# A change to a kernel

A Trainium2 kernel in Tile. Each change is traced through the code before it is run; then its result is given, and at the end why.

## The inputs

From the reference program:

~~~python
D_MODEL = 2048
BATCH = 1
SEQ = 256
DEPTH = 1
CHUNK = 64
Q_BLOCK = 128
PLE_DIM = 256
EPS = 1e-6
DN_HEADS = 8
DN_HEAD_DIM = 128
DN_WIDTH = DN_HEADS * DN_HEAD_DIM
CONV_K = 4
MLA_HEADS = 8
MLA_NOPE = 128
MLA_ROPE = 64
MLA_V = 128
KV_RANK = 512
MLA_WIDTH = MLA_HEADS * MLA_V
ROPE_BASE = 10000.0
D_FF = 4 * D_MODEL
IN_SIZES = (DN_WIDTH, DN_WIDTH, DN_WIDTH, DN_WIDTH, DN_HEADS, DN_HEADS,
            MLA_HEADS * (MLA_NOPE + MLA_ROPE), KV_RANK, MLA_ROPE, D_MODEL, D_MODEL)
D_IN = sum(IN_SIZES)
kernel_name = "hybrid_gdn_mla_parallel_block"
_drawn_inputs = setup_inputs
def setup_inputs(seed: int = 0) -> dict:
    key = jax.random.key(seed)
    ks = iter(jax.random.split(key, 40))
    f32 = jnp.float32
    def nrm(shape, fan_in):
        return jax.random.normal(next(ks), shape, f32) * (fan_in ** -0.5)
    def gain(n):
        return 1.0 + 0.02 * jax.random.normal(next(ks), (DEPTH, n), f32)
    x = jax.random.normal(next(ks), (BATCH, SEQ, D_MODEL), f32)
    p = jax.random.normal(next(ks), (DEPTH, BATCH, SEQ, PLE_DIM), f32)
    offset = jax.random.randint(next(ks), (BATCH,), 0, 4096, dtype=jnp.int32)
    positions = offset[:, None] + jnp.arange(SEQ, dtype=jnp.int32)[None, :]
    dt = jnp.exp(jax.random.uniform(next(ks), (DEPTH, DN_HEADS), f32,
                                    minval=math.log(1e-3), maxval=math.log(0.1)))
    dt_bias = dt + jnp.log(-jnp.expm1(-dt))
    a_log = jnp.log(jax.random.uniform(next(ks), (DEPTH, DN_HEADS), f32, minval=1.0, maxval=16.0))
    return {
        "x": x,
        "p": p,
        "positions": positions,
        "mix_norm": gain(D_MODEL),
        "w_in": nrm((DEPTH, D_MODEL, D_IN), D_MODEL),
        "conv_w": nrm((DEPTH, CONV_K, 3 * DN_WIDTH), CONV_K),
        "dt_bias": dt_bias,
        "a_log": a_log,
        "dn_out_norm": gain(DN_HEAD_DIM),
        "ckv_norm": gain(KV_RANK),
        "w_kv_up": nrm((DEPTH, KV_RANK, MLA_HEADS * (MLA_NOPE + MLA_V)), KV_RANK),
        "q_nope_norm": gain(MLA_NOPE),
        "q_rope_norm": gain(MLA_ROPE),
        "k_nope_norm": gain(MLA_NOPE),
        "k_rope_norm": gain(MLA_ROPE),
        "w_branch_a": nrm((DEPTH, DN_WIDTH, D_MODEL), DN_WIDTH),
        "w_branch_b": nrm((DEPTH, MLA_WIDTH, D_MODEL), MLA_WIDTH),
        "w_out": nrm((DEPTH, D_MODEL, D_MODEL), D_MODEL),
        "mlp_norm": gain(D_MODEL),
        "w_mlp_up": nrm((DEPTH, D_MODEL, D_FF), D_MODEL),
        "w_mlp_down": nrm((DEPTH, D_FF, D_MODEL), D_FF),
        "ple_norm": gain(D_MODEL),
        "w_ple_gate": nrm((DEPTH, D_MODEL, D_MODEL), D_MODEL),
        "w_ple": nrm((DEPTH, PLE_DIM, D_MODEL), PLE_DIM),
    }
def setup_inputs(seed=0):
    import zlib
    import numpy as np
    out = dict(_drawn_inputs(seed))
    spreads = {}
    factors = {'mix_norm': 4.806,
     'dn_out_norm': 21.584,
     'ckv_norm': 31.628,
     'q_nope_norm': 30.144,
     'q_rope_norm': 49.169,
     'k_nope_norm': 30.826,
     'k_rope_norm': 45.279,
     'mlp_norm': 13.577,
     'ple_norm': 200.0,
     'w_ple_gate': 23.128,
     'p': 8.0,
     'w_ple': 8.0}
    for name, (base, spread) in spreads.items():
        noise = np.random.default_rng([zlib.crc32(name.encode()), seed]).standard_normal(out[name].shape)
        drawn = base * np.exp(spread * noise) if base else spread * noise
        out[name] = __import__('jax').numpy.asarray(drawn.astype(out[name].dtype))
    for name, factor in factors.items():
        out[name] = (out[name] * factor).astype(out[name].dtype)
    return out
~~~

## The kernel

This version passes the check below. Parts that the changes do not touch are left out, as marked.

~~~python
from contextlib import ExitStack
import numpy as np
import concourse.bass as bass
import concourse.tile as tile
from concourse import mybir
from concourse._compat import with_exitstack
F32 = mybir.dt.float32
F32R = mybir.dt.float32r
I32 = mybir.dt.int32
AF = mybir.ActivationFunctionType
ALU = mybir.AluOpType
AX = mybir.AxisListType
PSUM = bass.MemoryType.PSUM
P = 128
T = 256
NT = 2
D = 2048
KD = D // P
EPS = 1e-6
# ... lines 20 to 25 left out
C_K = 1024
C_V = 2048
C_Z = 3072
C_B = 4096
C_MQ = 4112
C_CKV = 5648
C_KR = 6160
C_GA = 6224
C_GB = 8272
LEVELS = (1, 2, 4, 8, 16, 32, 64)
NPIECE = 5
# ... lines 37 to 39 left out
def _constants():
    i = np.arange(P)
    row, col = i[:, None], i[None, :]
    cols, at, n = [], {}, 0
    def put(name, a):
        nonlocal n
        a = np.broadcast_to(np.asarray(a, np.float32), (P, a.shape[-1]))
        at[name] = (n, n + a.shape[-1])
        n += a.shape[-1]
        cols.append(a)
    put("ident", np.eye(P))
    put("c_mid", ((row >= 64) & (row <= col)) * 1.0 - ((col < row) & (row < 64)) * 1.0)
    put("c_from", (row <= col) * 1.0)
    put("c_to", (row > col) * 1.0)
    put("cap", np.where(col >= row, 0.0, -BIG))
    put("blk", np.where((row < 64) & (col >= 64), -BIG, 0.0))
# ... lines 56 to 61 stand in the diff
    pieces, left = [], 1.0 / (2.0 * np.pi)
    for _ in range(NPIECE):
        c = float(_round12(left))
        pieces.append(c)
        left -= c
    put("turn", np.array(pieces)[None])
    return np.ascontiguousarray(np.concatenate(cols, axis=1), np.float32), at
CST, AT = _constants()
@with_exitstack
def hybrid_block(ctx: ExitStack, tc: tile.TileContext, a, dbg=None):
# ... lines 72 to 74 left out
    w_in = a["w_in"][0]
    cpool = ctx.enter_context(tc.tile_pool(name="cpool", bufs=1))
    wpool = ctx.enter_context(tc.tile_pool(name="wpool", bufs=1))
    lpool = ctx.enter_context(tc.tile_pool(name="lpool", bufs=1))
# ... lines 79 to 111 stand in the diff
        nc.gpsimd.dma_start(grow[r0 : r0 + n, :], a[name][0].rearrange("(r p) -> r p", p=P))
# ... lines 113 to 119 stand in the diff
    nc.gpsimd.dma_start(hw[:, 0:8], a["a_log"][0].partition_broadcast(P))
    nc.gpsimd.dma_start(hw[:, 8:16], a["dt_bias"][0].partition_broadcast(P))
    nc.gpsimd.dma_start(rg[:, 0, :], a["q_rope_norm"][0].partition_broadcast(P))
    nc.gpsimd.dma_start(rg[:, 1, :], a["k_rope_norm"][0].partition_broadcast(P))
    posi = cpool.tile([P, NT], I32, name="posi")
    with nc.allow_non_contiguous_dma(reason="256 positions"):
# ... lines 126 to 136 stand in the diff
    def rsqrt(src, n, mul, add, name, post=None):
        v = small(n, f"{name}v")
        nc.vector.tensor_scalar(v, src, float(mul), float(add), ALU.mult, ALU.add)
        h = small(n, f"{name}h", I32)
        nc.vector.tensor_scalar(h, v.bitcast(I32), 1, None, ALU.logical_shift_right)
        y = small(n, f"{name}y")
        nc.vector.tensor_scalar(y.bitcast(I32), h, -1.0, float(0x5F3759DF), ALU.mult, ALU.add)
        for it in range(3):
            u = small(n, f"{name}u")
            nc.vector.scalar_tensor_tensor(u, y, -0.5, y, ALU.mult, ALU.mult)
            nc.vector.tensor_tensor(u, u, v, ALU.mult)
            y2 = small(n, f"{name}y")
            nc.vector.scalar_tensor_tensor(y2, u, 1.5, y, ALU.add, ALU.mult)
            y = y2
        if post is not None:
            y2 = small(n, f"{name}y")
            nc.vector.tensor_scalar(y2, y, float(post), None, ALU.mult)
            y = y2
        return y
    def split(hi, lo, src, scale=None):
        if scale is None:
            nc.scalar.copy(hi, src)
            nc.vector.tensor_tensor(lo, src, hi.bitcast(F32), ALU.subtract)
# ... lines 160 to 166 stand in the diff
                for tb in range(NT):
                    nc.tensor.transpose(
                        tp[:, k * T + tb * P : k * T + (tb + 1) * P],
                        src[:, tb, (2 * j + k) * P : (2 * j + k + 1) * P],
                        ident,
                    )
            if scales is None:
                split(hi[:, 2 * j : 2 * j + 2, :].rearrange("p a b -> p (a b)"),
                      lo[:, 2 * j : 2 * j + 2, :].rearrange("p a b -> p (a b)"), tp)
            else:
# ... lines 177 to 190 stand in the diff
            self.tiles[n] = (hi, lo)
# ... lines 192 to 215 stand in the diff
        def load(i):
            g, k = steps[i]
            t = wpool.tile([P, 2, 512], F32, tag="raw", name=f"raw{i}", bufs=RAW_BUFS)
# ... lines 219 to 226 left out
        def cut(i):
            g, k = steps[i]
            t = raws.pop(i)[:, :, : g.n]
            hi = wpool.tile([P, 2, 512], F32R, tag="whi", name=f"whi{i}", bufs=SPLIT_BUFS)
            lo = wpool.tile([P, 2, 512], F32R, tag="wlo", name=f"wlo{i}", bufs=SPLIT_BUFS)
            split(hi[:, :, : g.n], lo[:, :, : g.n], t)
            parts[i] = (hi, lo)
# ... lines 234 to 245 stand in the diff
                if g.before:
                    g.before()
                ps = [psA.tile([P, 512], F32, tag="mm", name=f"ps{i}_{tb}") for tb in range(NT)]
# ... lines 249 to 254 stand in the diff
                        nc.tensor.matmul(
# ... lines 256 to 264 stand in the diff
    def total_rsqrt(ss, name):
        tot = small(NT, f"{name}t")
        nc.vector.tensor_reduce(tot, ss, AX.X, ALU.add)
# ... lines 268 to 285 stand in the diff
        posf = small(NT, "posf")
        nc.vector.tensor_copy(posf, posi)
        ang = small(64, "ang")
        for tb in range(NT):
            nc.vector.tensor_scalar(ang[:, tb * 32 : (tb + 1) * 32], C("inv"),
                                    posf[:, tb : tb + 1], None, ALU.mult)
        yield
        a1 = small(64, "ang1", F32R)
# ... lines 294 to 300 stand in the diff
                C("turn").unsqueeze(2).to_broadcast([P, NPIECE, 64]), ALU.mult)
# ... lines 302 to 308 stand in the diff
        f = small(64, "turnf")
        nc.vector.tensor_reduce(f, prod.rearrange("p a b c -> p c (a b)"), AX.X, ALU.add)
        for i, off in enumerate((0.25, 0.0)):
            g_ = small(64, "turng")
# ... lines 313 to 320 left out
    def rope(dst, src, tb, nh, name):
# ... lines 322 to 330 left out
        t4 = mid(f"rt4{name}", shape=(P, nh, 32), tag="ropet", bufs=4)
        nc.vector.tensor_tensor(t3, x2, cos, ALU.mult)
        nc.vector.tensor_tensor(t4, x1, sin, ALU.mult)
        nc.vector.tensor_tensor(dst[:, :, 32:64], t3, t4, ALU.add)
# ... lines 335 to 353 stand in the diff
            nc.vector.tensor_scalar(ab[:, tb, :], ps[tb][:, 0:16], rxc[tb], None, ALU.mult)
            nc.vector.tensor_scalar(kr[:, tb, :], ps[tb][:, 16:80], rxc[tb], None, ALU.mult)
        def work():
            yield from rotary_tables()
            ss = small(NT, "krs")
            for tb in range(NT):
                squares_n(kr[:, tb, :], ss[:, tb : tb + 1], ROPE, f"kr{tb}")
            r = rsqrt(ss, NT, 1.0 / ROPE, EPS, "rkr")
            yield
            kd = mid("krd", shape=(P, NT, ROPE), tag="krd", bufs=1)
            for tb in range(NT):
                nc.vector.scalar_tensor_tensor(kr[:, tb, :], kr[:, tb, :], r[:, tb : tb + 1],
                                               rg[:, 1, :], ALU.mult, ALU.mult)
                rope(kd[:, tb, :].unsqueeze(1), kr[:, tb, :].unsqueeze(1), tb, 1, f"k{tb}")
            yield
            tp = bank("tp_kr")
# ... lines 370 to 378 stand in the diff
    def evac_mq(g, ps):
        q = big(f"mq{g}", shape=(P, NT, 2, QW))
        for tb in range(NT):
            nc.scalar.activation(q[:, tb].rearrange("p a b -> p (a b)"), ps[tb], AF.Copy, scale=rxc[tb])
        def work():
            ss = small(8, "mqs")
# ... lines 385 to 403 left out
            for tb in range(NT):
                for e in range(2):
                    nc.tensor.transpose(tn[:, e * T + tb * P : e * T + (tb + 1) * P], q[:, tb, e, 0:HD], ident)
                    nc.tensor.transpose(tr[:ROPE, e * T + tb * P : e * T + (tb + 1) * P], rot[:, tb, e, :], ident)
            mla["qn"][g] = mid(f"qnT{g}")
            nc.scalar.activation(mla["qn"][g], tn, AF.Copy, scale=gain("q_nope_norm"))
# ... lines 410 to 417 stand in the diff
        mla["v"][g] = v
        ss = small(4, "kns")
        for tb in range(NT):
# ... lines 421 to 423 left out
        def work():
            for tb in range(NT):
                for e in range(2):
                    squares_n(kn[:, tb, e, :], ss[:, 2 * tb + e : 2 * tb + e + 1], HD, f"kn{g}{tb}{e}")
            r = rsqrt(ss, 4, 1.0 / HD, EPS, "rkn")
            yield
            nc.vector.tensor_tensor(kn.rearrange("p a b c -> p (a b) c"), kn.rearrange("p a b c -> p (a b) c"),
                                    r.unsqueeze(2).to_broadcast([P, 4, HD]), ALU.mult)
            tn = bank(f"tp_kn{g}")
            for tb in range(NT):
                for e in range(2):
                    nc.tensor.transpose(tn[:, e * T + tb * P : e * T + (tb + 1) * P], kn[:, tb, e, :], ident)
# ... lines 436 to 448 stand in the diff
            for e in range(2):
# ... lines 450 to 489 stand in the diff
    gmid = cpool.tile([P, NT, NH], F32, name="gmid")
    efrom = cpool.tile([P, NT, NH], F32, name="efrom")
    eto = cpool.tile([P, NT, NH], F32, name="eto")
    def gates():
# ... lines 494 to 498 left out
        nc.vector.tensor_scalar(t[:, 0], t[:, 0], 1.0, None, ALU.add)
        nc.vector.reciprocal(beta, t[:, 0])
# ... lines 501 to 508 stand in the diff
        nc.vector.tensor_tensor(s, e, d, ALU.mult)
        nc.vector.tensor_tensor(z, s, s, ALU.mult)
# ... lines 511 to 519 left out
        ps = bank("gsum")[:, : 6 * NH].rearrange("p (b m h) -> p b m h", b=NT, m=3)
        for tb in range(NT):
# ... lines 522 to 527 left out
    gdn = [dict() for _ in range(2)]
    def evac_conv(kind, half, ps):
# ... lines 530 to 536 stand in the diff
            tp = bank(f"tp_cv{kind}{half}{pair}").rearrange("p (h t) -> p h t", h=2)
            for e in range(2):
# ... lines 539 to 541 left out
            for e in range(2):
                h = 2 * pair + e
                ct = "qkv".index(kind) * 8 + half * 4 + h
                w = lambda s: convw[:, (3 - s) * 24 + ct : (3 - s) * 24 + ct + 1]
                nc.scalar.activation(acc[:, h, :], tp[:, e, :], AF.Copy, scale=w(0))
# ... lines 547 to 554 stand in the diff
        if kind == "q":
            g["qT"] = act
# ... lines 557 to 562 stand in the diff
                    nc.tensor.matmul(ps[:, tb * 4 + h : tb * 4 + h + 1], sq[:, h, tb * P : (tb + 1) * P], ones,
                                     start=True, stop=True)
            r = rsqrt(ps[:, 0:8], 8, 1.0, EPS, f"l2{kind}", post=HD**-0.5 if kind == "q" else None)
            rk = mid(f"r{kind}{half}", shape=(P, NT, 4), tag=f"r{kind}", bufs=2)
# ... lines 567 to 569 left out
        if kind in "kv":
            tm = big(f"tm{kind}{half}", shape=(P, NT, 4, HD))
            for tb in range(NT):
                tp = bank(f"tp_tm{kind}{half}{tb}")
                for h in range(4):
                    nc.tensor.transpose(tp[:, h * P : (h + 1) * P], act[:, h, tb * P : (tb + 1) * P], ident)
                if kind == "v":
                    nc.scalar.copy(tm[:, tb].rearrange("p a b -> p (a b)"), tp)
                else:
                    nc.vector.tensor_tensor(tm[:, tb], tp.rearrange("p (h d) -> p h d", h=4),
                                            rk[:, tb].unsqueeze(2).to_broadcast([P, 4, HD]), ALU.mult)
# ... lines 581 to 587 stand in the diff
                    for tb in range(NT):
                        nc.tensor.transpose(tp[:, e * T + tb * P : e * T + (tb + 1) * P],
                                            tm[:, tb, 2 * pair + e, :], ident)
                nc.scalar.copy(kT[:, 2 * pair : 2 * pair + 2, :].rearrange("p a b -> p (a b)"), tp)
# ... lines 592 to 597 left out
    v4 = lambda t: t.rearrange("p (h d) -> p h d", h=4)
    def inverse(half, tb):
        g = gdn[half]
        kT, qT = g["kT"], g["qT"]
        ts = slice(tb * P, (tb + 1) * P)
        ps = bank(f"gr{half}{tb}")
# ... lines 604 to 608 left out
        for h in range(4):
            c = half * 4 + h
            hs = slice(h * P, (h + 1) * P)
# ... lines 612 to 616 left out
        for pair in range(2):
# ... lines 618 to 622 left out
            for e in range(2):
                h = 2 * pair + e
                c = half * 4 + h
                hs = slice(h * P, (h + 1) * P)
# ... lines 627 to 631 left out
        lv = lambda b: C(f"lv{b}").unsqueeze(1).to_broadcast([P, 4, P])
        idb = ident.unsqueeze(1).to_broadcast([P, 4, P])
        def masked(b):
# ... lines 635 to 685 stand in the diff
        g = gdn[half]
        kT, qT, k, v = g["kT"], g["qT"], g["k"], g["v"]
        o = big(f"o{half}", shape=(P, NT, 512))
        o_tm[half] = o
        state = None
        for tb in range(NT):
# ... lines 692 to 704 left out
            for h in range(4):
                hs = slice(h * P, (h + 1) * P)
                nc.tensor.matmul(ps[:, hs], g["inv_t", tb][:, hs], r[:, hs], start=True, stop=True)
# ... lines 708 to 710 left out
            rq = g["rq"][:, tb]
# ... lines 712 to 722 left out
            for h in range(4):
                hs = slice(h * P, (h + 1) * P)
# ... lines 725 to 729 left out
            if tb == 0:
                kd = mid(f"kd{half}")
                nc.vector.tensor_tensor(v4(kd), k[:, 0], per_head(heads(eto, 0, half)), ALU.mult)
                ps = bank(f"st{half}")
                for h in range(4):
                    hs = slice(h * P, (h + 1) * P)
                    nc.tensor.matmul(ps[:, hs], kd[:, hs], vn[:, hs], start=True, stop=True)
# ... lines 737 to 749 stand in the diff
            for h in range(4):
                squares_n(o[:, tb, h * P : (h + 1) * P], ss[:, 4 * tb + h : 4 * tb + h + 1], HD, f"o{half}{tb}{h}")
            yield
        r = rsqrt(ss, 8, 1.0 / HD, EPS, "ro")
        yield
        for tb in range(NT):
# ... lines 756 to 765 stand in the diff
        for tb in range(NT):
            nc.scalar.activation(s[:, tb, :], ps[tb], AF.Sigmoid, scale=rxc[tb])
        store[n] = s
    def evac_bb(n, ps):
        for tb in range(NT):
            nc.vector.tensor_tensor(yb[n][:, tb, :], ps[tb], yb[n][:, tb, :], ALU.mult)
    def evac_ba(n, ps):
# ... lines 773 to 792 stand in the diff
            nc.vector.tensor_copy(r1, total_rsqrt(ss1, "r1"))
# ... lines 794 to 848 stand in the diff
    r2c = [r2[:, tb : tb + 1] for tb in range(NT)]
    def evac_down(c, n, ps):
# ... lines 851 to 856 left out
    pT = Acts("pT", 2, per=2)
    pw = [None] * 4
    def load_p():
        t = wide("pt", shape=(P, NT, T))
        nc.sync.dma_start(t, a["p"][0][0].rearrange("(b p) d -> p b d", p=P))
        hi, lo = pT.alloc(0, wide)
        tp = bank("tp_p")
        for k in range(2):
# ... lines 865 to 870 stand in the diff
            nc.scalar.copy(t[:, tb, :], ps[tb])
        pw[n] = t
    def evac_ple(n, ps):
        s = wide(f"sg{n}", shape=(P, NT, 512))
        for tb in range(NT):
# ... lines 876 to 879 left out
    def up(c):
        for n in range(4):
            before = enter_mlp if c == 0 and n == 0 else None
# ... lines 883 to 918 left out
~~~

## The check

Each version is built for the chip and then run in the instruction-level simulator with its race detector on. The run must end, and the outputs must be finite and agree with the reference within bounds. A version can fail by a data race, a semaphore race, a deadlock, NaN or inf, wrong values, a read of memory that it has not written, or a refusal by the build. The simulator fills memory that was never written with NaN and refuses most reads of bytes that still belong to an earlier tile. Tile gives a tile its slot at its first write; tiles of one tag take their slots in the order in which the code first writes them, while other ready work may be reordered; a deadlock over slots is found when the kernel is built. The race detector takes semaphore waits and drains, with what follows from them, as order. Queue order serves between TensorE's matmuls and transposes, except in the row-tile case below; on another engine it does not order a compute instruction's write after an earlier compute instruction's read, whatever the distance. It also counts as data races, when nothing orders them, two engines on one PSUM bank and 32-partition quadrant, reads included; two matmuls from different row tiles of one tiling mode into one bank and quadrant; and two Pool instructions in which different Q7 cores both read or both write the same 16 partitions, the cores being counted from each operand's start partition. A wait on an engine's compute instruction covers its earlier compute instructions. Most reads of SBUF or PSUM bytes last written under another tensor's name are refused, padding included.

## Change 1, to the kernel above

~~~diff
--- before.py
+++ after.py
@@ -56,6 +56,11 @@
     for b in LEVELS:
         same = row // (2 * b) == col // (2 * b)
         put(f"lv{b}", same * ((row // b) % 2 == 0) * ((col // b) % 2 == 1) * 1.0)
+    for b in LEVELS[1:-1]:
+        put(f"bd{b}", (row // (2 * b) == col // (2 * b)) * 1.0)
+    for b in LEVELS[:-1]:
+        put(f"one{b}", ((row // b) % 2 == 0) * 1.0 * np.ones((1, 1)))
+        put(f"two{b}", ((row // b) % 2 == 1) * 1.0 * np.ones((1, 1)))
     half = ROPE // 2
     e = (-np.arange(half, dtype=np.float32) / np.float32(half)).astype(np.float64)
     put("inv", np.power(10000.0, e).astype(np.float32)[None])
@@ -79,33 +84,35 @@
     tiny = ctx.enter_context(tc.tile_pool(name="tiny", bufs=2))
     psA = ctx.enter_context(tc.tile_pool(name="psA", bufs=4, space=PSUM))
     psB = ctx.enter_context(tc.tile_pool(name="psB", bufs=4, space=PSUM))
-    RAW_BUFS, SPLIT_BUFS, BIG_BUFS = 6, 3, 22
+    RAW_BUFS, SPLIT_BUFS, AHEAD, BIG_BUFS = 5, 4, 3, 23
     def big(name, dt=F32, shape=(P, 1024)):
         return lpool.tile(list(shape), dt, tag="b4", name=name, bufs=BIG_BUFS)
     def bank(name):
         return psB.tile([P, 512], F32, tag="ms", name=name)
     def small(n, name, dt=F32):
-        return tiny.tile([P, n], dt, tag=f"t{name}", name=name)
+        return tiny.tile([P, n], dt, tag=f"t{name}", name=name, bufs=1 if n == 64 else 2)
     def dump(name, ap):
         if name in dbg:
             nc.sync.dma_start(dbg[name], ap)
-    xs = []
-    for n in range(4):
+    def load_x(n, eng):
         t = big(f"x{n}", shape=(P, NT, 512))
-        nc.sync.dma_start(t, x[:, n * 512 : (n + 1) * 512].rearrange("(b p) d -> p b d", p=P))
-        xs.append(t)
+        eng.dma_start(t, x[:, n * 512 : (n + 1) * 512].rearrange("(b p) d -> p b d", p=P))
+        return t
     cst = cpool.tile([P, CST.shape[1]], F32, name="cst")
     nc.scalar.dma_start(cst[:, :P], a["cst"][:, :P])
+    gmix = big("gmix", shape=(KD, P))
+    nc.scalar.dma_start(gmix, a["mix_norm"][0].rearrange("(r p) -> r p", p=P))
+    x_in = [load_x(n, nc.scalar) for n in range(4)]
     nc.gpsimd.dma_start(cst[:, P:], a["cst"][:, P:])
     def C(name):
         lo, hi = AT[name]
         return cst[:, lo:hi]
     ident = C("ident")
-    rows = (("mix_norm", 16), ("mlp_norm", 16), ("ple_norm", 16), ("ckv_norm", 4),
+    rows = (("mlp_norm", 16), ("ple_norm", 16), ("ckv_norm", 4),
             ("dn_out_norm", 1), ("q_nope_norm", 1), ("k_nope_norm", 1))
     nrows = sum(n for _, n in rows)
-    grow = cpool.tile([nrows, P], F32, name="grow")
-    crow = cpool.tile([96, P], F32, name="crow")
+    rowt = big("rowt", shape=(P, 2, P))
+    grow, crow = rowt[:nrows, 0, :], rowt[:96, 1, :]
     gcol = {}
     r0 = 0
     for name, n in rows:
@@ -113,7 +120,8 @@
         gcol[name] = r0
         r0 += n
     nc.gpsimd.dma_start(crow, a["conv_w"][0].rearrange("k (c p) -> (k c) p", p=P))
-    gains = cpool.tile([P, nrows], F32, name="gains")
+    gains = cpool.tile([P, nrows + KD], F32, name="gains")
+    gcol["mix_norm"] = nrows
     convw = cpool.tile([P, 96], F32, name="convw")
     hw = cpool.tile([P, 16], F32, name="hw")
     rg = cpool.tile([P, 2, ROPE], F32, name="rg")
@@ -126,11 +134,16 @@
         nc.gpsimd.dma_start(posi, a["positions"][0].rearrange("(b p) -> p b", p=P))
     ones = cpool.tile([P, 1], F32, name="ones")
     nc.vector.memset(ones, 1.0)
-    tp = bank("tp_gain")
-    nc.tensor.transpose(tp[:, :nrows], grow, ident[:nrows, :nrows])
-    nc.tensor.transpose(tp[:, 64:160], crow, ident[:96, :96])
-    nc.vector.tensor_copy(gains, tp[:, :nrows])
-    nc.vector.tensor_copy(convw, tp[:, 64:160])
+    tp = bank("tp_mix")
+    nc.tensor.transpose(tp[:, :KD], gmix, ident[:KD, :KD])
+    nc.vector.tensor_copy(gains[:, nrows:], tp[:, :KD])
+    def gain_columns():
+        tp = bank("tp_gain")
+        nc.tensor.transpose(tp[:, :nrows], grow, ident[:nrows, :nrows])
+        nc.tensor.transpose(tp[:, 64:160], crow, ident[:96, :96])
+        nc.vector.tensor_copy(gains[:, :nrows], tp[:, :nrows])
+        nc.vector.tensor_copy(convw, tp[:, 64:160])
+        yield
     def gain(name, k=0):
         c = gcol[name] + k
         return gains[:, c : c + 1]
@@ -160,7 +173,7 @@
         else:
             nc.scalar.activation(hi, src, AF.Copy, scale=scale)
             nc.vector.scalar_tensor_tensor(lo, src, scale, hi.bitcast(F32), ALU.mult, ALU.subtract)
-    def to_feature_major(src, hi, lo, name, scales=None):
+    def to_feature_major(src, hi, lo, name, scales=None, done=None, k0=0):
         for j in range(src.shape[2] // (2 * P)):
             tp = bank(f"tp_{name}{j}")
             for k in range(2):
@@ -177,14 +190,17 @@
                 for k in range(2):
                     split(hi[:, 2 * j + k, :], lo[:, 2 * j + k, :], tp[:, k * T : (k + 1) * T],
                           scales[2 * j + k])
-            yield
-    def run(g):
-        for _ in g:
-            pass
+            if done is not None:
+                done.ready.update((k0 + 2 * j, k0 + 2 * j + 1))
+            yield
     class Acts:
         def __init__(self, name, nk, per=4):
             self.name, self.per = name, per
             self.tiles = [None] * (nk // per)
+            self.ready = set()
+        def fill(self, n, src, scales=None, pool=None):
+            hi, lo = self.alloc(n, pool)
+            return to_feature_major(src, hi, lo, f"{self.name}{n}", scales, self, n * self.per)
         def alloc(self, n, pool=None):
             hi = (pool or big)(f"{self.name}h{n}", F32R, (P, self.per, T))
             lo = (pool or big)(f"{self.name}l{n}", F32R, (P, self.per, T))
@@ -192,24 +208,39 @@
             return hi, lo
         def at(self, k, part, tb):
             return self.tiles[k // self.per][part][:, k % self.per, tb * P : (tb + 1) * P]
-    side = []
-    def weave(n):
-        for _ in range(n):
-            while side:
+    class Lane:
+        def __init__(self):
+            self.work, self.last = [], -9
+        def add(self, *gens):
+            self.work.extend(gens)
+        def step(self):
+            while self.work:
                 try:
-                    next(side[0])
-                    break
+                    return next(self.work[0]) is not False
                 except StopIteration:
-                    side.pop(0)
-            else:
-                return
-    def drain():
-        while side:
-            weave(1)
+                    self.work.pop(0)
+            return False
+    lanes = [Lane() for _ in range(4)]
+    L_MLA, L_CONV, L_SOLVE, L_TURN = lanes
+    GAP = 2
+    clock = [0, 0]
+    def weave(force=False):
+        clock[0] += 1
+        for i in range(len(lanes)):
+            n = (clock[1] + i) % len(lanes)
+            if (force or clock[0] - lanes[n].last >= GAP) and lanes[n].step():
+                lanes[n].last = clock[0]
+                clock[1] = n + 1
+                return True
+        return False
+    def until(cond):
+        while not cond():
+            if not weave(True):
+                raise RuntimeError("side work cannot go on")
     class Group:
-        def __init__(self, acts, w, c0, n, nk, evac, weave=0, before=None, w2=None):
+        def __init__(self, acts, w, c0, n, nk, evac, before=None, w2=None):
             self.acts, self.w, self.c0, self.n, self.nk = acts, w, c0, n, nk
-            self.evac, self.weave, self.before, self.w2 = evac, weave, before, w2
+            self.evac, self.before, self.w2 = evac, before, w2
     def stream(groups):
         steps = [(g, k) for g in groups for k in range(0, g.nk, 2)]
         raws, parts = {}, {}
@@ -234,12 +265,12 @@
         n = len(steps)
         for i in range(min(RAW_BUFS, n)):
             load(i)
-        for i in range(min(2, n)):
+        for i in range(min(AHEAD, n)):
             cut(i)
         ps = None
         for i, (g, k0) in enumerate(steps):
-            if i + 2 < n:
-                cut(i + 2)
+            if i + AHEAD < n:
+                cut(i + AHEAD)
             if i + RAW_BUFS < n:
                 load(i + RAW_BUFS)
             if k0 == 0:
@@ -249,6 +280,7 @@
             hi, lo = parts.pop(i)
             for j in range(2):
                 k = k0 + j
+                until(lambda: k in g.acts.ready)
                 for tb in range(NT):
                     o = ps[tb][:, : g.n]
                     for n_, (part, w) in enumerate(((0, hi), (0, lo), (1, hi))):
@@ -256,9 +288,11 @@
                             o, g.acts.at(k, part, tb), w[:, j, : g.n],
                             start=(k == 0 and n_ == 0), stop=(k == g.nk - 1 and n_ == 2),
                         )
+                if j == 0:
+                    weave()
             if k0 + 2 >= g.nk:
                 g.evac([p_[:, : g.n] for p_ in ps])
-            weave(g.weave)
+            weave()
     def squares(src, dst, name):
         junk = tiny.tile([P, 512], F32, tag="junk", name=f"junk_{name}", bufs=1)
         nc.scalar.activation(junk, src, AF.Square, accum_out=dst)
@@ -268,18 +302,21 @@
         return rsqrt(tot, NT, 1.0 / D, EPS, name)
     hT = Acts("hT", KD)
     ss0 = cpool.tile([P, NT, 4], F32, name="ss0")
-    for n in range(4):
-        hi, lo = hT.alloc(n)
-        run(to_feature_major(xs[n], hi, lo, f"h{n}", [gain("mix_norm", 4 * n + k) for k in range(4)]))
-    for n in range(4):
-        for tb in range(NT):
-            squares(xs[n][:, tb, :], ss0[:, tb, n : n + 1], f"x{n}{tb}")
     rx = cpool.tile([P, NT], F32, name="rx")
-    nc.vector.tensor_copy(rx, total_rsqrt(ss0, "rx"))
     rxc = [rx[:, tb : tb + 1] for tb in range(NT)]
+    def normed():
+        for n in range(4):
+            yield from hT.fill(n, x_in[n], [gain("mix_norm", 4 * n + k) for k in range(4)])
+        for n in range(4):
+            for tb in range(NT):
+                squares(x_in[n][:, tb, :], ss0[:, tb, n : n + 1], f"x{n}{tb}")
+            yield
+        nc.vector.tensor_copy(rx, total_rsqrt(ss0, "rx"))
+        yield
+    L_TURN.add(normed())
     mix = ExitStack()
     mpool = mix.enter_context(tc.tile_pool(name="mpool", bufs=1))
-    def mid(name, dt=F32, shape=(P, 512), tag="b2", bufs=18):
+    def mid(name, dt=F32, shape=(P, 512), tag="b2", bufs=16):
         return mpool.tile(list(shape), dt, tag=tag, name=name, bufs=bufs)
     trig = cpool.tile([P, 2, NT, 32], F32, name="trig")
     def rotary_tables():
@@ -294,7 +331,7 @@
         nc.vector.tensor_copy(a1, ang)
         a2 = small(64, "ang2")
         nc.vector.tensor_tensor(a2, ang, a1.bitcast(F32), ALU.subtract)
-        prod = mid("prod", shape=(P, 2, NPIECE, 64), tag="trig", bufs=2)
+        prod = big("prod", shape=(P, 2, NPIECE, 64))
         for i, s in enumerate((a1.bitcast(F32), a2)):
             nc.vector.tensor_tensor(
                 prod[:, i], s.unsqueeze(1).to_broadcast([P, NPIECE, 64]),
@@ -302,7 +339,7 @@
         yield
         magic = float(1.5 * 2**23)
         flat = prod.rearrange("p a b c -> p (a b c)")
-        whole = mid("whole", shape=(P, 2 * NPIECE * 64), tag="trig", bufs=2)
+        whole = big("whole", shape=(P, 2 * NPIECE * 64))
         nc.vector.tensor_scalar(whole, flat, magic, -magic, ALU.add, ALU.add)
         nc.vector.tensor_tensor(flat, flat, whole, ALU.subtract)
         yield
@@ -335,19 +372,22 @@
     cT = Acts("cT", 4)
     krT = cpool.tile([ROPE, T], F32, name="krT")
     ab = cpool.tile([P, NT, 16], F32, name="ab")
-    mla = {"qn": [None] * 4, "qr": [None] * 4, "kn": [None] * 4, "v": [None] * 4}
+    mla = {"kr": False, "ob": 0, "qn": [None] * 4, "qr": [None] * 4, "kn": [None] * 4, "v": [None] * 4}
     def evac_ckv(ps):
         t = big("ckv", shape=(P, NT, 512))
         for tb in range(NT):
             nc.scalar.activation(t[:, tb, :], ps[tb], AF.Copy, scale=rxc[tb])
-        ss = small(NT, "ckvs")
-        for tb in range(NT):
-            squares(t[:, tb, :], ss[:, tb : tb + 1], f"ckv{tb}")
-        r = rsqrt(ss, NT, 1.0 / 512, EPS, "rckv")
-        for tb in range(NT):
-            nc.vector.tensor_scalar(t[:, tb, :], t[:, tb, :], r[:, tb : tb + 1], None, ALU.mult)
-        hi, lo = cT.alloc(0)
-        run(to_feature_major(t, hi, lo, "ckv", [gain("ckv_norm", k) for k in range(4)]))
+        def work():
+            ss = small(NT, "ckvs")
+            for tb in range(NT):
+                squares(t[:, tb, :], ss[:, tb : tb + 1], f"ckv{tb}")
+            yield
+            r = rsqrt(ss, NT, 1.0 / 512, EPS, "rckv")
+            for tb in range(NT):
+                nc.vector.tensor_scalar(t[:, tb, :], t[:, tb, :], r[:, tb : tb + 1], None, ALU.mult)
+            yield
+            yield from cT.fill(0, t, [gain("ckv_norm", k) for k in range(4)])
+        L_MLA.add(work())
     def evac_small(ps):
         kr = mid("kr", shape=(P, NT, ROPE), tag="kr", bufs=2)
         for tb in range(NT):
@@ -370,9 +410,10 @@
             for tb in range(NT):
                 nc.tensor.transpose(tp[:ROPE, tb * P : (tb + 1) * P], kd[:, tb, :], ident)
             nc.vector.tensor_copy(krT, tp[:ROPE, :T])
-            yield
-        side.append(work())
-        side.append(gates())
+            mla["kr"] = True
+            yield
+        L_MLA.add(work())
+        L_CONV.add(gates())
     def squares_n(src, dst, n, name):
         junk = tiny.tile([P, 512], F32, tag="junk", name=f"junk_{name}", bufs=1)
         nc.scalar.activation(junk[:, :n], src, AF.Square, accum_out=dst)
@@ -410,8 +451,8 @@
             mla["qr"][g] = mid(f"qrT{g}", shape=(ROPE, 512))
             nc.vector.tensor_copy(mla["qr"][g], tr[:ROPE, :])
             yield
-        side.append(work())
-    obT = Acts("obT", 8, per=2)
+        L_MLA.add(work())
+    obT = Acts("obT", 8)
     def evac_kv(g, ps):
         kn = mid(f"kn{g}", shape=(P, NT, 2, HD))
         v = mid(f"vb{g}", shape=(P, NT, 2, HD))
@@ -436,13 +477,13 @@
             mla["kn"][g] = mid(f"knT{g}")
             nc.scalar.activation(mla["kn"][g], tn, AF.Copy, scale=gain("k_nope_norm"))
             yield
+            while not mla["kr"]:
+                yield False
             yield from attention(g)
-        side.append(work())
+        L_MLA.add(work())
     def attention(g):
         qn, qr, kn, v = (mla[c][g] for c in ("qn", "qr", "kn", "v"))
-        ptA, ptB = bank(f"ptA{g}"), None
-        pt0 = mid(f"pt0{g}", shape=(P, 2, T))
-        pt1 = mid(f"pt1{g}", shape=(P, 2, P), tag="b1", bufs=2)
+        prs = []
         for qb in range(NT):
             nk = (qb + 1) * P
             sc = bank(f"sc{g}{qb}").rearrange("p (e k) -> p e k", e=2)
@@ -450,40 +491,44 @@
                 qs = slice(e * T + qb * P, e * T + (qb + 1) * P)
                 nc.tensor.matmul(sc[:, e, :nk], qn[:, qs], kn[:, e * T : e * T + nk], start=True, stop=False)
                 nc.tensor.matmul(sc[:, e, :nk], qr[:, qs], krT[:, :nk], start=False, stop=True)
-            yield
             diag = sc[:, :, qb * P : (qb + 1) * P]
             nc.vector.tensor_tensor(diag, diag, C("blk").unsqueeze(1).to_broadcast([P, 2, P]), ALU.add)
             mx = small(2, "smx")
             nc.vector.tensor_reduce(mx, sc[:, :, :nk], AX.X, ALU.max)
             nm = small(2, "snm")
             nc.vector.tensor_scalar(nm, mx, -SCALE, None, ALU.mult)
-            yield
             pr = mid(f"pr{g}{qb}", shape=(P, 2, T))
             sm = small(2, "ssm")
             for e in range(2):
                 nc.scalar.activation(pr[:, e, :nk], sc[:, e, :nk], AF.Exp, bias=nm[:, e : e + 1], scale=SCALE,
                                      accum_out=sm[:, e : e + 1])
+            prs.append(pr)
+            yield
             rs = small(2, "srs")
             nc.vector.reciprocal(rs, sm)
             for e in range(2):
                 nc.vector.tensor_scalar(pr[:, e, :nk], pr[:, e, :nk], rs[:, e : e + 1], None, ALU.mult)
             yield
-            if qb == 1:
-                ptB = bank(f"ptB{g}")
-            for e in range(2):
-                nc.tensor.transpose(ptA[:, e * T + qb * P : e * T + (qb + 1) * P], pr[:, e, 0:P], ident)
-                if qb == 1:
-                    nc.tensor.transpose(ptB[:, e * P : (e + 1) * P], pr[:, e, P:T], ident)
-            yield
-        nc.scalar.copy(pt0.rearrange("p a b -> p (a b)"), ptA)
-        nc.vector.tensor_copy(pt1.rearrange("p a b -> p (a b)"), ptB[:, :T])
+        pt0 = mid(f"pt0{g}", shape=(P, 2, T))
+        pt1 = mid(f"pt1{g}", shape=(P, 2, P), tag="b1", bufs=2)
+        pA, pB = bank(f"ptA{g}"), bank(f"ptB{g}")
+        for e in range(2):
+            for qb in range(NT):
+                nc.tensor.transpose(pA[:, e * T + qb * P : e * T + (qb + 1) * P], prs[qb][:, e, 0:P], ident)
+            nc.tensor.transpose(pB[:, e * P : (e + 1) * P], prs[1][:, e, P:T], ident)
+        nc.scalar.copy(pt0.rearrange("p a b -> p (a b)"), pA)
+        nc.vector.tensor_copy(pt1.rearrange("p a b -> p (a b)"), pB[:, :T])
         yield
         ov = bank(f"ov{g}")
         for e in range(2):
             nc.tensor.matmul(ov[:, e * T : (e + 1) * T], v[:, 0, e, :], pt0[:, e, :], start=True, stop=False)
             nc.tensor.matmul(ov[:, e * T + P : (e + 1) * T], v[:, 1, e, :], pt1[:, e, :], start=False, stop=True)
-        hi, lo = obT.alloc(g, mid)
-        split(hi.rearrange("p a b -> p (a b)"), lo.rearrange("p a b -> p (a b)"), ov)
+        if g % 2 == 0:
+            obT.alloc(g // 2)
+        hi, lo = (t[:, 2 * (g % 2) : 2 * (g % 2) + 2, :].rearrange("p a b -> p (a b)") for t in obT.tiles[g // 2])
+        split(hi, lo, ov)
+        obT.ready.update((2 * g, 2 * g + 1))
+        mla["ob"] += 1
         yield
     beta = cpool.tile([P, NT, NH], F32, name="beta")
     gate = cpool.tile([P, NT, NH], F32, name="gate")
@@ -501,8 +546,8 @@
         u, e = t[:, 1], t[:, 2]
         nc.vector.tensor_tensor(u, ab[:, :, 8:16], hb(8), ALU.add)
         nc.vector.scalar_tensor_tensor(e, u, -1.0, u, ALU.mult, ALU.min)
-        yield
         nc.scalar.activation(e, e, AF.Exp)
+        yield
         d, s, z, q = t[:, 3], t[:, 4], t[:, 5], t[:, 6]
         nc.vector.tensor_scalar(d, e, 2.0, None, ALU.add)
         nc.vector.reciprocal(d, d)
@@ -530,7 +575,7 @@
         ev = big(f"ev{kind}{half}", shape=(P, NT, 512))
         for tb in range(NT):
             nc.scalar.activation(ev[:, tb, :], ps[tb], AF.Copy, scale=rxc[tb])
-        side.append(conv(kind, half, ev))
+        L_CONV.add(conv(kind, half, ev))
     def conv(kind, half, ev):
         acc = big(f"cv{kind}{half}", shape=(P, 4, T))
         for pair in range(2):
@@ -547,8 +592,8 @@
                 for s in (1, 2, 3):
                     nc.vector.scalar_tensor_tensor(acc[:, h, s:], tp[:, e, : T - s], w(s), acc[:, h, s:],
                                                    ALU.mult, ALU.add)
-                yield
-        act = big(f"sl{kind}{half}", shape=(P, 4, T))
+            yield
+        act = acc
         nc.scalar.activation(act.rearrange("p a b -> p (a b)"), acc.rearrange("p a b -> p (a b)"), AF.Silu)
         yield
         g = gdn[half]
@@ -557,6 +602,7 @@
         if kind in "qk":
             sq = big(f"sq{kind}{half}", shape=(P, 4, T))
             nc.scalar.activation(sq.rearrange("p a b -> p (a b)"), act.rearrange("p a b -> p (a b)"), AF.Square)
+            yield
             ps = bank(f"l2{kind}{half}")
             for tb in range(NT):
                 for h in range(4):
@@ -581,7 +627,7 @@
                 yield
             g[kind] = tm
         if kind == "k":
-            kT = big(f"kT{half}", shape=(P, 4, T))
+            kT = act
             for pair in range(2):
                 tp = bank(f"tp_kT{half}{pair}")
                 for e in range(2):
@@ -635,51 +681,65 @@
             n = mid(f"n{half}{tb}_{b}")
             nc.vector.tensor_tensor(v4(n), v4(at), lv(b), ALU.mult)
             return n
+        def packed(name, b):
+            return mid(f"{name}{half}{tb}_{b}", shape=(P, 4, b), tag=name, bufs=2)
         inv_t = mid(f"e{half}{tb}_1")
         n = masked(1)
         nc.vector.tensor_tensor(v4(inv_t), idb, v4(n), ALU.subtract)
         yield
-        inv = None
-        for b in LEVELS[1:]:
-            tp = bank(f"ti{half}{tb}_{b}")
-            if inv is None:
-                inv = mid(f"d{half}{tb}_1")
+        cols = None
+        for b in LEVELS[:-1]:
+            ps = bank(f"tx{half}{tb}_{b}")[:, : 4 * b].rearrange("p (h c) -> p h c", h=4)
+            for h in range(4):
+                nc.tensor.matmul(ps[:, h, :], n[:, h * P : (h + 1) * P], ones if cols is None else cols[:, h, :],
+                                 start=True, stop=True)
+            if b > 1:
+                xx = packed("xx", b)
+                nc.scalar.copy(xx, ps)
+                yield
+                ps = bank(f"td{half}{tb}_{b}")[:, : 4 * b].rearrange("p (h c) -> p h c", h=4)
                 for h in range(4):
-                    hs = slice(h * P, (h + 1) * P)
-                    nc.tensor.transpose(tp[:, hs], inv_t[:, hs], ident)
-                nc.scalar.copy(inv, tp)
-                yield
-                tp = bank(f"tx{half}{tb}_{b}")
-            n = masked(b)
-            for h in range(4):
-                hs = slice(h * P, (h + 1) * P)
-                nc.tensor.matmul(tp[:, hs], n[:, hs], inv[:, hs], start=True, stop=True)
-            xx = mid(f"xx{half}{tb}_{b}")
-            nc.scalar.copy(xx, tp)
-            yield
-            tp = bank(f"td{half}{tb}_{b}")
-            if b != LEVELS[-1]:
+                    nc.tensor.matmul(ps[:, h, :], inv_t[:, h * P : (h + 1) * P], xx[:, h, :], start=True, stop=True)
+            cols2 = packed("cols", 2 * b)
+            if cols is None:
+                one = C("one1").unsqueeze(1).to_broadcast([P, 4, 1])
+                two = C("two1").unsqueeze(1).to_broadcast([P, 4, 1])
+                nc.vector.scalar_tensor_tensor(cols2[:, :, 0:1], ps, -1.0, one, ALU.mult, ALU.add)
+                nc.vector.tensor_copy(cols2[:, :, 1:2], two)
+            else:
+                nc.vector.scalar_tensor_tensor(cols2[:, :, 0:b], cols, C(f"one{b}"), ps, ALU.mult, ALU.subtract)
+                nc.vector.tensor_scalar(cols2[:, :, b : 2 * b], cols, C(f"two{b}"), None, ALU.mult)
+                nb = P // (2 * b)
+                full = mid(f"d{half}{tb}_{b}")
                 for h in range(4):
-                    hs = slice(h * P, (h + 1) * P)
-                    nc.tensor.matmul(tp[:, hs], inv_t[:, hs], xx[:, hs], start=True, stop=True)
-                inv2 = mid(f"d{half}{tb}_{b}")
-                nc.vector.tensor_tensor(inv2, inv, tp, ALU.subtract)
+                    nc.vector.tensor_tensor(
+                        full[:, h * P : (h + 1) * P].rearrange("p (n c) -> p n c", n=nb),
+                        cols2[:, h, :].unsqueeze(1).to_broadcast([P, nb, 2 * b]),
+                        C(f"bd{b}").rearrange("p (n c) -> p n c", n=nb), ALU.mult)
+                n = masked(2 * b)
                 yield
                 tp = bank(f"te{half}{tb}_{b}")
                 for h in range(4):
                     hs = slice(h * P, (h + 1) * P)
-                    nc.tensor.transpose(tp[:, hs], inv2[:, hs], ident)
-                inv_t2 = mid(f"e{half}{tb}_{b}")
-                nc.scalar.copy(inv_t2, tp)
-                inv = inv2
-            else:
-                for h in range(4):
-                    hs = slice(h * P, (h + 1) * P)
-                    nc.tensor.matmul(tp[:, hs], xx[:, hs], inv_t[:, hs], start=True, stop=True)
-                inv_t2 = mid(f"e{half}{tb}_{b}")
-                nc.vector.tensor_tensor(inv_t2, inv_t, tp, ALU.subtract)
-            inv_t = inv_t2
-            yield
+                    nc.tensor.transpose(tp[:, hs], full[:, hs], ident)
+                inv_t = mid(f"e{half}{tb}_{b}")
+                nc.scalar.copy(inv_t, tp)
+            if b == 1:
+                n = masked(2)
+            cols = cols2
+            yield
+        b = LEVELS[-1]
+        ps = bank(f"tx{half}{tb}_{b}")[:, : 4 * b].rearrange("p (h c) -> p h c", h=4)
+        for h in range(4):
+            nc.tensor.matmul(ps[:, h, :], n[:, h * P : (h + 1) * P], cols[:, h, 0:b], start=True, stop=True)
+        xx = packed("xx", b)
+        nc.scalar.copy(xx, ps)
+        yield
+        ps = bank(f"td{half}{tb}_{b}")[:b, : 4 * b].rearrange("p (h c) -> p h c", h=4)
+        for h in range(4):
+            nc.tensor.matmul(ps[:, h, :], xx[:, h, :], inv_t[:, h * P + b : (h + 1) * P], start=True, stop=True)
+        nc.vector.tensor_scalar(v4(inv_t)[:b, :, b:], ps, -1.0, None, ALU.mult)
+        yield
         g["inv_t", tb] = inv_t
     o_tm = [None, None]
     def recur(half):
@@ -737,13 +797,16 @@
                 state = mid(f"st{half}")
                 nc.scalar.copy(state, ps)
                 yield
-    oaT = Acts("oaT", 8, per=2)
+        g["done"] = True
+    oaT = Acts("oaT", 8)
     def evac_z(half, ps):
         z = big(f"z{half}", shape=(P, NT, 512))
         for tb in range(NT):
             nc.scalar.activation(z[:, tb, :], ps[tb], AF.Silu, scale=rxc[tb])
-        side.append(gated(half, z))
+        L_SOLVE.add(gated(half, z))
     def gated(half, z):
+        while not gdn[half].get("done"):
+            yield False
         o = o_tm[half]
         ss = small(8, "os")
         for tb in range(NT):
@@ -756,10 +819,7 @@
             nc.vector.tensor_tensor(v4(o[:, tb, :]), v4(o[:, tb, :]), per_head(r[:, 4 * tb : 4 * tb + 4]), ALU.mult)
             nc.vector.tensor_tensor(o[:, tb, :], o[:, tb, :], z[:, tb, :], ALU.mult)
             yield
-        for j in range(2):
-            hi, lo = oaT.alloc(2 * half + j, mid)
-            yield from to_feature_major(o[:, :, 2 * j * P : (2 * j + 2) * P], hi, lo, f"oa{half}{j}",
-                                        [gain("dn_out_norm")] * 2)
+        yield from oaT.fill(half, o, [gain("dn_out_norm")] * 4)
     yb, ga, yT = [None] * 4, [None] * 4, Acts("yT", KD)
     def evac_gate(store, name, n, ps):
         s = big(f"{name}{n}", shape=(P, NT, 512))
@@ -773,20 +833,22 @@
         for tb in range(NT):
             nc.vector.tensor_tensor(ga[n][:, tb, :], ps[tb], ga[n][:, tb, :], ALU.mult)
             nc.vector.tensor_tensor(yb[n][:, tb, :], yb[n][:, tb, :], ga[n][:, tb, :], ALU.add)
-        hi, lo = yT.alloc(n)
-        run(to_feature_major(yb[n], hi, lo, f"y{n}"))
+        L_TURN.add(yT.fill(n, yb[n]))
     nT = Acts("nT", KD)
     ss1 = cpool.tile([P, NT, 4], F32, name="ss1")
     r1 = cpool.tile([P, NT], F32, name="r1")
     r1c = [r1[:, tb : tb + 1] for tb in range(NT)]
+    xs = [None] * 4
+    def reload_x():
+        for n in range(4):
+            xs[n] = load_x(n, nc.sync)
     def residual(n, ps, acts, ss, name, norm):
         for tb in range(NT):
             nc.vector.tensor_tensor(xs[n][:, tb, :], ps[tb], xs[n][:, tb, :], ALU.add)
             if acts is not None:
                 squares(xs[n][:, tb, :], ss[:, tb, n : n + 1], f"{name}{n}{tb}")
         if acts is not None:
-            hi, lo = acts.alloc(n)
-            run(to_feature_major(xs[n], hi, lo, f"{name}{n}", [gain(norm, 4 * n + k) for k in range(4)]))
+            L_TURN.add(acts.fill(n, xs[n], [gain(norm, 4 * n + k) for k in range(4)]))
     def evac_wo(n, ps):
         residual(n, ps, nT, ss1, "n", "mlp_norm")
         if n == 3:
@@ -794,55 +856,53 @@
     part = lambda f, *args: (lambda ps: f(*args, ps))
     wa, wb, wo = a["w_branch_a"][0], a["w_branch_b"][0], a["w_out"][0]
     wkv = a["w_kv_up"][0]
-    def chain(*gens):
-        for g in gens:
-            yield from g
     def solve(half):
+        while mla["ob"] < 4 or not all(c in gdn[half] for c in ("qT", "kT", "k", "v", "rq")):
+            yield False
         yield from inverse(half, 0)
         yield from inverse(half, 1)
         yield from recur(half)
     def evac_v(half, ps):
         evac_conv("v", half, ps)
-        side.append(solve(half))
-    W = 3
+        L_SOLVE.add(solve(half))
     groups = [
         Group(hT, w_in, C_CKV, 512, KD, evac_ckv),
         Group(hT, w_in, C_B, 80, KD, evac_small, w2=[(w_in, C_B, 16), (w_in, C_KR, 64)]),
     ]
     for g in range(4):
-        groups.append(Group(hT, w_in, C_MQ + 384 * g, 384, KD, part(evac_mq, g), W))
-    for g in range(4):
-        groups.append(Group(cT, wkv, 512 * g, 512, 4, part(evac_kv, g), W, before=drain if g == 0 else None))
+        groups.append(Group(hT, w_in, C_MQ + 384 * g, 384, KD, part(evac_mq, g)))
+        groups.append(Group(cT, wkv, 512 * g, 512, 4, part(evac_kv, g)))
     for half in range(2):
-        groups.append(Group(hT, w_in, C_K + 512 * half, 512, KD, part(evac_conv, "k", half), W))
-        groups.append(Group(hT, w_in, 512 * half, 512, KD, part(evac_conv, "q", half), W))
-        groups.append(Group(hT, w_in, C_V + 512 * half, 512, KD, part(evac_v, half), W))
+        groups.append(Group(hT, w_in, C_K + 512 * half, 512, KD, part(evac_conv, "k", half)))
+        groups.append(Group(hT, w_in, 512 * half, 512, KD, part(evac_conv, "q", half)))
+        groups.append(Group(hT, w_in, C_V + 512 * half, 512, KD, part(evac_v, half)))
     for n in range(4):
-        groups.append(Group(hT, w_in, C_GB + 512 * n, 512, KD, part(evac_gate, yb, "gb", n), W))
+        groups.append(Group(hT, w_in, C_GB + 512 * n, 512, KD, part(evac_gate, yb, "gb", n)))
     for n in range(4):
-        groups.append(Group(obT, wb, 512 * n, 512, 8, part(evac_bb, n), W))
+        groups.append(Group(obT, wb, 512 * n, 512, 8, part(evac_bb, n)))
     for half in range(2):
-        groups.append(Group(hT, w_in, C_Z + 512 * half, 512, KD, part(evac_z, half), W))
+        groups.append(Group(hT, w_in, C_Z + 512 * half, 512, KD, part(evac_z, half)))
     for n in range(4):
-        groups.append(Group(hT, w_in, C_GA + 512 * n, 512, KD, part(evac_gate, ga, "ga", n), W))
-        groups.append(Group(oaT, wa, 512 * n, 512, 8, part(evac_ba, n), W, before=drain if n == 0 else None))
+        groups.append(Group(hT, w_in, C_GA + 512 * n, 512, KD, part(evac_gate, ga, "ga", n)))
     for n in range(4):
-        groups.append(Group(yT, wo, 512 * n, 512, KD, part(evac_wo, n)))
+        groups.append(Group(oaT, wa, 512 * n, 512, 8, part(evac_ba, n)))
+    for n in range(4):
+        groups.append(Group(yT, wo, 512 * n, 512, KD, part(evac_wo, n), before=reload_x if n == 0 else None))
     wu, wd, wg, wp = a["w_mlp_up"][0], a["w_mlp_down"][0], a["w_ple_gate"][0], a["w_ple"][0]
     state = {}
     def enter_mlp():
         mix.close()
         state["pool"] = ctx.enter_context(tc.tile_pool(name="upool", bufs=1))
     def wide(name, dt=F32, shape=(P, 1024)):
-        return state["pool"].tile(list(shape), dt, tag="u4", name=name, bufs=13)
+        return state["pool"].tile(list(shape), dt, tag="u4", name=name, bufs=11)
     uT = [Acts(f"uT{c}", KD) for c in range(4)]
+    L_MLA.add(gain_columns())
     def evac_up(c, n, ps):
         r = wide(f"r{c}{n}", shape=(P, NT, 512))
         for tb in range(NT):
             nc.scalar.activation(r[:, tb, :], ps[tb], AF.Relu, scale=r1c[tb])
             nc.vector.tensor_tensor(r[:, tb, :], r[:, tb, :], r[:, tb, :], ALU.mult)
-        hi, lo = uT[c].alloc(n, wide)
-        run(to_feature_major(r, hi, lo, f"u{c}{n}"))
+        L_TURN.add(uT[c].fill(n, r, None, wide if c % 2 else None))
     gT = Acts("gT", KD)
     ss2 = cpool.tile([P, NT, 4], F32, name="ss2")
     r2 = cpool.tile([P, NT], F32, name="r2")
@@ -865,6 +925,7 @@
             for tb in range(NT):
                 nc.tensor.transpose(tp[:, k * T + tb * P : k * T + (tb + 1) * P], t[:, tb, k * P : (k + 1) * P], ident)
         split(hi.rearrange("p a b -> p (a b)"), lo.rearrange("p a b -> p (a b)"), tp)
+        pT.ready.update((0, 1))
     def evac_pw(n, ps):
         t = wide(f"pw{n}", shape=(P, NT, 512))
         for tb in range(NT):
~~~

### Trace

1. The hunks, in order.
- Constants: `bd2..bd32` (5 × 128 columns) and `one`/`two` for six levels are added, 652 columns or 2608 B per partition.
- Pools: raw goes 6→5, split 3→4, `b4` 22→23; 64-wide tiny tiles get one buffer; the cutting distance `AHEAD` is 3.
- Loading: x comes through `load_x`; `gmix` and `rowt` are `b4` tiles; `grow` and `crow` become views of `rowt`.
- Gains: mix_norm moves to the last 16 columns of `gains`; the other columns are filled by a generator, `gain_columns`.
- `to_feature_major` and `Acts` gain a `ready` set and `fill`.
- `side`/`drain` become four `Lane`s, `weave` with `GAP = 2`, and `until`.
- `stream`: `until` before each k, a weave after j == 0, a weave after the evacuation.
- `normed()`: filling hT, the squares and the write of `rx` become side work on `L_TURN`.
- `prod` and `whole` move to `b4`; `b2` goes 18→16.
- `evac_ckv`, `evac_small`, kv and attention: side work on lanes, with a `kr` flag; obT is written in halves.
- Gates, conv (`act = acc`, `kT = act`), the packed inverse, `recur`'s `done`, `gated`, oaT and yT; x reload; MLP pool 13→11; `gain_columns` queued on `L_MLA`.

2. Constants: `one{b}` is [P,1] data, so `put` broadcasts a one-column array. `C("one1").unsqueeze(1).to_broadcast([P, 4, 1])` has matching shape. As a scalar, `C(f"one{b}")` is a [P,1] fp32 operand, which VectorE takes.

3. Space before the MLP: raw −4096, split +8192, `b4` +4096, `cst` +2608, `grow`/`crow` −1024, `b2` −4096, `trig` −5120, `xx` and `cols` +2048 each, and several 256 B tiny slots removed. Growth is a few KiB at most; the base total stands in omitted lines and cannot be formed. In the MLP phase `u4` gives back 8192.

4. First use of mix_norm: `nc.tensor.transpose(tp[:, :KD], gmix, ident[:KD, :KD])` and `tensor_copy(gains[:, nrows:], ...)` stand in straight code, before any generator runs. Those gain columns are written before `normed` reads them.

5. Who writes `rx` before its first reader? The old code wrote it in straight code before `stream`. Now the only write is `nc.vector.tensor_copy(rx, total_rsqrt(ss0, "rx"))` at the end of `normed()`. Its first reader is `evac_ckv`, in straight code of the first group: `nc.scalar.activation(t[:, tb, :], ps[tb], AF.Copy, scale=rxc[tb])`. The order in which these lines are issued depends on the lanes, so they are run by hand.

6. Steps inside `normed()`: each `hT.fill` has 512 / 256 = 2 yields, so four fills give steps 1 to 8. The squares are steps 9 to 12. The thirteenth call of `next` writes `rx`.

7. Start of `stream`: L_MLA holds `gain_columns`, L_TURN holds `normed`, the others are empty. At i = 0, k = 0, `until` calls `weave(True)`:
- clock 1, starting at lane 0: `gain_columns` runs and yields None, so it counts; `clock[1]` = 1.
- clock 2, lanes 1 and 2 empty, lane 3: turn step 1, ready {0, 1}, last = 2.

After j == 0, clock 3: lane 0 only exhausts its generator, giving False; lane 3 has 3 − 2 = 1 < `GAP`. Nothing runs. k = 1 is ready. The final weave, clock 4: 4 − 2 = 2, turn step 2, ready up to 3.

8. Middle trips: at i = 1 k = 2 and 3 are ready, so `until` forces nothing. Clock 5 is refused, clock 6 runs step 3. In general the weave at the end of trip i has clock 4 + 2i and runs turn step i + 2. Trip i needs k = 2i and 2i + 1, made by step i + 1, always already done. Trip 6 ends at clock 16 with step 8, ready up to 15.

9. Last trip of the ckv group, i = 7, k0 = 14: both k are ready; the weave after j == 0 is clock 17, 17 − 16 = 1, refused. Then `k0 + 2 >= g.nk` (16 ≥ 16) calls `g.evac` before the trip's closing weave. Eight of thirteen turn steps have run. No square of x has been issued, `ss0` is unwritten, and `rx` has no writer.

10. Does any line close this? `Group(hT, w_in, C_CKV, 512, KD, evac_ckv)` has no `before`; `until` tests only `g.acts.ready`, which holds the k indices and says nothing of `rx`; `evac_ckv` has no wait of its own. The scaling by `rxc[tb]` stays outside the new `work()`. Dependencies are tracked from the access history in issue order, so a write issued later becomes a write after the read, never its source. `rx` is a `cpool` tile with one buffer, and nothing printed sets it beforehand. The scale operand is thus memory never written. This is fixed by Python order, the same on every schedule.

11. The next group: `evac_small` comes eight trips later. Turn and MLA work then share the weaves, two per trip with a gap of two per lane, so the turn lane can advance about one step per trip. From the closing weave of trip 7 to trip 14 that is 8 steps, where 5 are needed. `rx` should be written by then, so the fault is confined to the ckv group.

12. Attention: `while not mla["kr"]: yield False` lies on L_MLA behind the work that sets `kr`, queued there earlier, so it passes. Its `pA` quarters come from transposes, which do not accumulate. `ov` keeps the earlier flag pattern.

13. `act = acc`: Silu writes in place element for element; `kT` overwrites `act` after the transposes into `tm`, a write after reads that Tile tracks across engines. The l2 sums read `sq`, not `act`.

14. Inverse at b = 1: n·ones for each head gives the even-row column; `full` for b ≥ 2 repeats packed columns under the `bd` mask. At b = 64, `ps[:b]` is M = 64 on partitions 0–63, and `v4(inv_t)[:b, :, b:]` is written from the same partitions. The transposed product xxᵀ·inv_t, times -1.0, is the upper right block. Shapes agree.

15. Lanes at the end: `solve` waits for `mla["ob"] < 4` on another lane, and `gated` queues on L_SOLVE behind both solves, so `done` is reached. No cycle of waits appears. `r1` is written directly in `evac_wo` at n == 3, after all four residuals.

16. Weighing: the certain fault is the read of `rxc[tb]` in `evac_ckv`, at turn step 8 of 13. It is met at the first evacuation, before any value reaches an output. The forecast is a read of never-written memory; a builder refusal of a tile read with no write, or a NaN report, are the less likely forms of the same fault.

Verdict before the run: it reads memory that it has not written, or goes out of bounds (chance of passing: 4 in 100).

### Result

The version read memory that it had not written, or went out of bounds.

~~~text
RuntimeError: Attempt to read data for sbuf tensor rx_110 (id: 20) accessed memory that's uninitialized
~~~

## Trying a fix

Steps 9 and 10 found this fault: the message's `rx_110` is the `rx` that `evac_ckv` reads as `scale=rxc[tb]` with eight of `normed()`'s thirteen steps run. The repair must issue the remaining five before that read. Waiting at the evacuation leaves the ckv matmuls overlapping the hT fill.

~~~diff
--- before.py
+++ after.py
@@ -313,4 +313,5 @@
             yield
         nc.vector.tensor_copy(rx, total_rsqrt(ss0, "rx"))
+        hT.ready.add("rx")
         yield
     L_TURN.add(normed())
@@ -375,4 +376,5 @@
     mla = {"kr": False, "ob": 0, "qn": [None] * 4, "qr": [None] * 4, "kn": [None] * 4, "v": [None] * 4}
     def evac_ckv(ps):
+        until(lambda: "rx" in hT.ready)
         t = big("ckv", shape=(P, NT, 512))
         for tb in range(NT):
~~~

`until` forces the four squares steps and the step that writes `rx`, and its flag is set before the last yield, so it stops before an empty lane raises. These steps need no PSUM bank and no result of the waiting matmuls. Later readers follow. The five forced calls advance `clock`, which shifts the later interleaving of the lanes and so the order over the 23 `b4` slots and four `ms` banks. The main risk is a fault that this early stop hid. Chance of passing: 77 in 100.

The patched version passed the check.

The run confirms that writing `rx` before `evac_ckv` reads it clears the fault, in the simulator only; the patched version was not run on a chip. The patch cures it. It gives up spreading the last five steps of `normed()` over the next group's trips. The `before` of the ckv `Group` could hold the same wait, but would put all thirteen steps ahead of its matmuls.

## Why change 1 failed

Tile orders a read after the writes already issued, and a write issued later cannot be its source. Before the change, straight code ahead of `stream` gave that order; afterwards `until` guarded only the k indices.

A chip would be harmed too: the scale would be whatever bytes lay in SBUF. The later normalisation of ckv would largely cancel a positive finite value, but not a zero, negative or NaN one.

The trace in hindsight. Steps 5 to 10 decided it, and they hold on a recount. The sums of step 3 also hold: 652 columns, 2608 B.

Step 11 is one too high: the closing weave of trip 7, clock 18, goes to the new work on `L_MLA`, so the turn lane has only 7 turns by the end of trip 14, at the odd clocks 19 to 31. It needs 5 and would take them at clocks 19 to 27, so the conclusion of the step stands. Step 14 misnames the first product: the matmul gives nᵀ·ones, which is nonzero on odd rows, and `one1` minus it is the packed column 0.

Step 3 rested on left-out lines for the base total. The run of the patched version settles that total and the packed inverse for the simulator, as those lines stand unchanged there. It does not settle the failing version's lane order after the ckv evacuation, since the forced steps move the clock from there on.

To carry over. When straight code that writes a shared tile becomes a generator advanced in slices, count the slices issued before each reader in straight code. Unless that count always reaches the write, the reader needs a guard that implies the write, not one that covers only earlier products of the same generator.
